# A change to a kernel

A Trainium2 kernel in raw Bass. Each change is traced through the code before it is run; then its result is given, and at the end why.

## The inputs

From the reference program:

~~~python
D_MODEL = 1024
BATCH = 1
SEQ = 1024
DEPTH = 1
CTX_LEN = 256
GRID_W = 64
D_MIX = D_MODEL
D_LRU = D_MIX // 2
LRU_BLOCKS = 8
LRU_BLOCK_W = D_LRU // LRU_BLOCKS
CONV_W = 4
LRU_C = 8.0
GLA_HEADS = 4
D_GLA_V = D_MIX - D_LRU
D_GLA_K = D_GLA_V // 2
GLA_DK = D_GLA_K // GLA_HEADS
GLA_DV = D_GLA_V // GLA_HEADS
GATE_RANK = 16
GATE_TAU = 16.0
GLA_CHUNK = 64
N_EXPERTS = 32
TOP_K = 4
D_EXPERT = D_MODEL
SWIGLU_LIMIT = 7.0
SWIGLU_ALPHA = 1.702
MOE_BLOCK = 128
N_MOD = 6
DEEPNORM_ALPHA = (2.0 * DEPTH) ** 0.25
DEEPNORM_BETA = (8.0 * DEPTH) ** -0.25
LN_EPS = 1e-5
RMS_EPS = 1e-6
SPLIT_SIZES = (D_LRU, D_LRU, D_GLA_K, D_GLA_K, D_GLA_V, D_GLA_V, GATE_RANK)
D_IN = sum(SPLIT_SIZES)
SPLIT_POINTS = tuple(sum(SPLIT_SIZES[:i + 1]) for i in range(len(SPLIT_SIZES) - 1))
kernel_name = "hymba_rglru_gla_moe_dit_layer"
f32 = jnp.float32
~~~

The reference program's inputs, by name, type and shape:

~~~text
x: float32 [1, 1024, 1024]
c: float32 [1, 1024]
ctx: float32 [1, 256, 1024]
c_ctx: float32 [1024]
w_ada: float32 [1, 1024, 6144]
b_ada: float32 [1, 6144]
w_in: float32 [1, 1024, 2576]
conv_w: float32 [1, 4, 512]
conv_b: float32 [1, 512]
lru_wa: float32 [1, 2, 8, 64, 64]
lru_ba: float32 [1, 2, 512]
lru_wx: float32 [1, 2, 8, 64, 64]
lru_bx: float32 [1, 2, 512]
lru_lam: float32 [1, 2, 512]
gla_wa: float32 [1, 2, 16, 256]
gla_ba: float32 [1, 2, 256]
gla_norm_g: float32 [1, 512]
w_out: float32 [1, 1024, 1024]
ln1_g: float32 [1, 1024]
ln1_b: float32 [1, 1024]
w_router: float32 [1, 1024, 32]
b_router: float32 [1, 32]
w_gate: float32 [1, 32, 1024, 1024]
b_gate: float32 [1, 32, 1024]
w_up: float32 [1, 32, 1024, 1024]
b_up: float32 [1, 32, 1024]
w_down: float32 [1, 32, 1024, 1024]
b_down: float32 [1, 32, 1024]
ln2_g: float32 [1, 1024]
ln2_b: float32 [1, 1024]
~~~

## The kernel

This version passes the check below. Parts that the changes do not touch are left out, as marked.

~~~python
import math
from contextlib import ExitStack
import concourse.bass as bass
from concourse import mybir
ALU = mybir.AluOpType
ACT = mybir.ActivationFunctionType
AX_X = mybir.AxisListType.X
F32 = mybir.dt.float32
I32 = mybir.dt.int32
U32 = mybir.dt.uint32
P = 128
BANK = 512
ds = bass.ds
class Chain:
    def __init__(self, eng, sem):
        self.eng, self.sem, self.n = eng, sem, 0
    def link(self, ins):
        self.n += 1
        ins.then_inc(self.sem, 1)
        self.eng.wait_ge(self.sem, self.n)
def layer(nc, x, c, ctx, c_ctx, w_ada, b_ada, w_in, conv_w, conv_b, lru_wa, lru_ba, lru_wx, lru_bx,
          lru_lam, gla_wa, gla_ba, gla_norm_g, w_out, ln1_g, ln1_b, w_router, b_router, w_gate,
          b_gate, w_up, b_up, w_down, b_down, ln2_g, ln2_b, out):
    SEQ, D = x.shape[1], x.shape[2]
# ... lines 25 to 28 left out
    KD = D // P
    NT, NTC = SEQ // P, CTX // P
    D_LRU = conv_w.shape[2]
    JL = D_LRU // P
# ... lines 33 to 38 left out
    NE, TOPK = w_router.shape[2], 4
# ... lines 40 to 42 left out
    HT, QR = 64, 32
    QW = D // 4
# ... lines 45 to 49 left out
    GUP, DNP = 8, 4
    NC = 8
    J_TYP, J_ORD, J_E, J_FIRST, J_LIVE, J_NJ, J_STORED, J_THREE = range(8)
    TROWS = OUTER * INNER + 4
# ... lines 54 to 60 left out
    with ctxs:
        def sb(name, shape, dt=F32):
            return ctxs.enter_context(nc.sbuf_tensor(name, shape, dt))
        def sem(name):
            return ctxs.enter_context(nc.semaphore(name))
        ident = sb("ident", [P, P])
# ... lines 67 to 76 left out
        tab = sb("tab", [1, NC * TROWS], I32)
# ... lines 78 to 81 left out
        def reg(off, *shape):
            n = 1
            for s in shape:
                n *= s
            assert off + n <= AW
            v = arena[:, off:off + n]
            if len(shape) == 2:
                v = v.rearrange("p (a b) -> p a b", a=shape[0])
            if len(shape) == 3:
                v = v.rearrange("p (a b c) -> p a b c", a=shape[0], b=shape[1])
            if len(shape) == 4:
                v = v.rearrange("p (a b c d) -> p a b c d", a=shape[0], b=shape[1], c=shape[2])
            return v
        O_YT, O_XL, O_QT, O_KT, O_V, O_AL, O_U, O_L, O_W, O_Z = (
            0, 8192, 13312, 15360, 17920, 23040, 24320, 34560, 39680, 42752)
        YT = reg(O_YT, KD, SEQ)
        XL = reg(O_XL, JL, L)
# ... lines 99 to 102 left out
        wada1 = [reg(off, 2, 4 * BANK) for off in (0, 4096, O_U, O_U + 4096)]
# ... lines 104 to 106 left out
        arow1 = ada_flat[:, 2048:2048 + BANK]
        prow = reg(O_L, P)
        xin = reg(O_QT, NT + NTC, D)
        uT = reg(O_U, KD, L)
        wv = reg(4096, KD, BANK)
# ... lines 112 to 114 left out
        lH = YT[:, 0:JL]
        gelu_ = reg(O_L + 4096, 2, BANK)
# ... lines 117 to 127 left out
        wout = reg(O_XL, KD, D)
        O_X1 = 24576
        X1 = reg(O_X1, NT, D)
        o = O_X1 + 8192
        xres = reg(o, 2, D); o += 2048
        ybuf = reg(o, 2, D); o += 2048
        h2b = reg(o, 2, D); o += 2048
# ... lines 135 to 140 stand in the diff
        OH = reg(o, NT, TOPK, NE); o += 1024
        Mx = reg(o, NT, NE); o += 256
        Mc = reg(o, NT, NE); o += 256
        lgt = reg(o, NT, NE); o += 256
# ... lines 145 to 148 left out
        iot = reg(o, NE); o += 32
        assert o <= AW
        o = O_X1 + 8192 + 2048
        tmpO = reg(o, NT, TOPK, NE); o += 1024
        Gx = reg(o, NT, NE); o += 256
        rt = reg(o, 16, NE); o += 512
# ... lines 155 to 158 left out
        assert o <= O_X1 + 8192 + 6144
        slot_is = reg(O_X1, NT, TOPK, P)
        job_is = reg(O_X1 + 4096, NT, TOPK, JOBS, 2)
# ... lines 162 to 180 left out
        tabc = small[:, 32:32 + NC].bitcast(I32)
# ... lines 182 to 189 left out
        ring = [reg(2048 * q, 2, D) for q in range(GUP + DNP)]
        o = O_X1 + 8192
        xg = reg(o, D); o += 1024
        xT = reg(o, KD, P); o += 1024
        gb = reg(o, D); o += 1024
        ub = reg(o, D); o += 1024
        sg = reg(o, D); o += 1024
        aT = reg(o, KD, P); o += 1024
        yb = reg(o, D); o += 1024
# ... lines 199 to 205 stand in the diff
        psall = ctxs.enter_context(nc.psum_tensor("psall", [P, 8 * BANK], F32))
        ps = [psall[:, i * BANK:(i + 1) * BANK] for i in range(8)]
        psG, psU = psall[:, 0:2 * BANK], psall[:, 2 * BANK:4 * BANK]
        psT, psY = psall[:, 4 * BANK:6 * BANK], psall[:, 6 * BANK:8 * BANK]
        FULL = [(0, P, 0, 0, D)]
        HALF = [(HT * j, HT * j + HT, 0, BANK * j, BANK) for j in range(2)]
        QUARTER = [(QR * j, QR * j + QR, BANK, QW * j, QW) for j in range(4)]
        JOB_KINDS = {4: (FULL, 0, D), 3: (HALF + QUARTER, 0, BANK + QW), 2: (HALF, 0, BANK), 1: (QUARTER, BANK, BANK + QW)}
        QUARTER_AT = {1: P - QR, 3: HT - QR}
# ... lines 215 to 239 left out
            sem("on_act"), sem("on_dve"), sem("on_turned"), sem("gla_done"))
        d_wout, d_ln1 = sem("d_wout"), sem("d_ln1")
        d_xres = [sem("d_xres0"), sem("d_xres1")]
        out_mm, y_gated, x1_ready, h2_ready, h2_stored, h2_turned, h2T_ready, logit_mm = (
# ... lines 244 to 249 stand in the diff
            sem("iota_ready"), sem("top_exp_in"), sem("top_exp"), sem("tab_stored"), sem("tab_ready"))
        tab_col, moe_clear = sem("tab_col"), sem("moe_clear")
# ... lines 252 to 258 stand in the diff
            sem("g_biased"), sem("sg_ready"), sem("u_clipped"), sem("ug_ready"), sem("act_ready"))
        act_turned, aT_act, aT_dve = sem("act_turned"), sem("aT_act"), sem("aT_dve")
        y_dve, y_stored, yq_stored, yb_free = sem("y_dve"), sem("y_stored"), sem("yq_stored"), sem("yb_free")
# ... lines 262 to 271 left out
        tiles = [("conv", j, j * P, P) for j in range(JL)]
# ... lines 273 to 275 left out
        tiles += [("gate", j, D_LRU + j * P, P) for j in range(JL)]
        tiles += [("g", j, CG + j * P, P) for j in range(HEADS)]
        for n, (kind, j, c0, w) in enumerate(tiles):
            if n == JL:
# ... lines 280 to 290 left out
        for lstep in range(2 * JL):
# ... lines 292 to 316 left out
        def half(ap):
# ... lines 318 to 325 left out
        def settle(eng):
            eng.sem_inc(settled, 1)
# ... lines 328 to 338 left out
        def _(sp):
# ... lines 340 to 355 left out
            for j in range(4):
                sp.dma_start(wada1[j], wada_v[:, 2 * j:2 * j + 2, 0:4 * BANK]).then_inc(d_wada[j], 16)
# ... lines 358 to 375 left out
            for d in range(2):
                for g, w in ((0, lru_wa), (1, lru_wx)):
                    for h in range(2):
                        q = (d * 2 + g) * JL
                        sp.dma_start(lruw[64 * h:64 * h + 64, q:q + JL, 64 * h:64 * h + 64],
# ... lines 381 to 383 left out
            sp.dma_start(ada_flat, b_ada[0:1, 2 * D:6 * D].partition_broadcast(P).rearrange("p a n -> p (a n)")).then_inc(d_bada, 16)
# ... lines 385 to 387 left out
            sp.dma_start(wv, win_v[:, :, CV:CV + BANK]).then_inc(d_wv, 16)
# ... lines 389 to 397 left out
            sp.dma_start(wout, w_out[0].rearrange("(k p) n -> p k n", p=P)).then_inc(d_wout, 16)
# ... lines 399 to 401 left out
            for i, v in enumerate((ln1_g, ln1_b)):
                sp.dma_start(ln1r[:, i], v.partition_broadcast(P).rearrange("p a n -> p (a n)")).then_inc(d_ln1, 16)
            sp.dma_start(wrt, w_router[0].rearrange("(k p) e -> p k e", p=P)).then_inc(d_rt, 16)
            sp.dma_start(brt, b_router.partition_broadcast(P).rearrange("p a n -> p (a n)")).then_inc(d_rt, 16)
            def gu_pieces(e, u):
                for q in range(GUP):
                    if u is not None:
                        sp.wait_ge(gu_used, GUP * u + (q + 1))
                    w_v = (w_gate, w_up)[q % 2][0].rearrange("e (q c p) n -> e q p c n", c=2, p=P)[:, q // 2]
                    sp.dma_start(ring[q], w_v[ds(e, 1)].rearrange("a p c n -> p (a c) n")).then_inc(d_gu[q], 16)
# ... lines 412 to 429 left out
            sp.dma_start(tab[0:1, :], tab_dram[0:TROWS].rearrange("a b -> (a b)").unsqueeze(0)).then_inc(tab_ready, 16)
            sp.wait_ge(tab_ready, 16)
            def dn_pieces(e, u):
                for q in range(DNP):
                    sp.wait_ge(dn_used, DNP * u + (q + 1))
# ... lines 435 to 444 stand in the diff
            bias_rows(0)
            with sp.Fori(0, OUTER) as o4:
                live = sp.value_load(tab[0:1, ds(o4 * (INNER * NC) + J_LIVE, 1)], min_val=0, max_val=1)
                with sp.If(live > 0):
                    with sp.Fori(0, INNER) as i4:
                        u = o4 * INNER + i4
                        nxt = sp.value_load(tab[0:1, ds(u * NC + (2 * NC + J_FIRST), 1)], min_val=0, max_val=1)
                        with sp.If(nxt > 0):
                            e = sp.value_load(tab[0:1, ds(u * NC + (2 * NC + J_E), 1)], min_val=0, max_val=NE - 1)
                            gu_pieces(e, u)
                            sp.wait_ge(gu_free, u + 2)
                            bias_rows(e)
                        now = sp.value_load(tab[0:1, ds(u * NC + (NC + J_FIRST), 1)], min_val=0, max_val=1)
                        with sp.If(now > 0):
                            ed = sp.value_load(tab[0:1, ds(u * NC + (NC + J_E), 1)], min_val=0, max_val=NE - 1)
# ... lines 460 to 462 left out
            njobs = sp.value_load(tab[0:1, J_NJ:J_NJ + 1], min_val=1, max_val=MAXJ)
            sp.wait_ge(dn_used, njobs * DNP + DNP)
            for i, v in enumerate((ln2_g, ln2_b)):
                sp.dma_start(ln2r[:, i], v.partition_broadcast(P).rearrange("p a n -> p (a n)")).then_inc(d_ln2, 16)
# ... lines 467 to 471 left out
                sp.dma_start(out[0, t * P:(t + 1) * P, :], fin[:, t]).then_inc(fin_stored, 16)
            sp.wait_ge(fin_stored, 16 * NT)
        def gate_up(pe, kind, u, order_, k0, k1):
# ... lines 475 to 529 stand in the diff
                    what(4)
                with eng.Else():
                    what(3)
                eng.nop()
            with eng.Else():
                with eng.If(t == 2):
                    what(2)
                with eng.If(t == 1):
                    what(1)
                eng.nop()
        def job_row(eng, regs, row):
            eng.reg_load(regs, tab[0:1, ds(row * NC, len(regs))])
        def typ_of(eng, reg):
            return eng.snap(reg, min_val=0, max_val=4)
        def ord_of(eng, reg, bounded):
            eng.reg_alu(bounded, reg, 16, ALU.max)
            return eng.snap(bounded, min_val=16, max_val=16 * NE)
        def turn(pe, src, n, first=0):
            for k in range(first, n):
                mm = pe.transpose(psT[:, k * P:(k + 1) * P], src[:, k * P:(k + 1) * P], ident[:, :])
            return mm
        @block.tensor
        def _(pe):
            pe.wait_ge(const_ready, 1)
            pe.wait_ge(d_par, 16 * 10)
            pe.transpose(ps[0][:, 0:NPAR], prow[0:NPAR, :], ident[0:NPAR, 0:NPAR]).then_inc(par_turned, 1)
            pe.wait_ge(cs_ready, 1)
            for k in range(KD):
                if k % 2 == 0:
                    pe.wait_ge(d_wada[k // 2], 16)
                for j in range(4):
                    mm = pe.matmul(ps[1][32 * j:32 * j + 2, :], csil[:, k, :], wada1[k // 2][:, k % 2, j * BANK:(j + 1) * BANK],
                                   start=(k == 0), stop=(k == KD - 1), skip_group_check=True)
            mm.then_inc(ada_used, 1)
            def turn_ada():
                pe.wait_ge(arow1_ready, 4)
                for q in range(2 * KD):
                    j, m = q // 4, q % 4
                    r = slice(32 * j, 32 * j + 2)
                    mm = pe.transpose(ps[j][:, 2 * m:2 * m + 2], arow1[r, m * P:(m + 1) * P], ident[r, r])
                mm.then_inc(arow1_out, 1)
            n = 0
            for grp, (t0, t1) in enumerate(((0, 4), (4, 8), (8, 10))):
                pe.wait_ge(d_x[grp], 16)
                for k in range(KD):
# ... lines 575 to 578 left out
                    for i, t in enumerate(range(t0, t1)):
                        mm = pe.transpose(ps[4 + n % 4][:, i * P:(i + 1) * P], xin[:, t, k * P:(k + 1) * P], ident[:, :])
# ... lines 581 to 584 left out
            def decay_logits(pr, d):
# ... lines 586 to 589 left out
                else:
                    pe.wait_ge(adarow_done, NADA)
                    pe.wait_ge(lru_sig, 12 * JL)
# ... lines 593 to 597 left out
            for what, i in plan:
# ... lines 599 to 611 left out
                if what == "ada":
# ... lines 613 to 617 left out
                    pe.wait_ge(lru_sig, min(3 * i + 3, 12 * JL))
# ... lines 619 to 677 left out
            def outputs(pr, T):
# ... lines 679 to 681 left out
                for h in range(2):
                    for d in range(2):
                        pe.matmul(o_at(T, h), gSc[:, T % 2, h, d, :],
                                  V[:, T, (2 * pr + h) * DV:(2 * pr + h + 1) * DV], start=(d == 0), stop=False,
                                  skip_group_check=True)
                for d in range(2):
                    for c, h in ((0, 0), (1, 1), (0, 1), (1, 0)):
                        ch = 2 * T + c
                        mm = pe.matmul(o_at(T, h)[64 * c:64 * c + 64], gQ[pr][64 * h:64 * h + 64, d, ch * CH:(ch + 1) * CH],
                                       gS[64 * h:64 * h + 64, d, slot(order[d].index(ch)), :], start=False,
                                       stop=(d == 1), skip_group_check=True)
# ... lines 693 to 700 left out
            def turn_outputs(pr):
                for T in range(NT):
# ... lines 703 to 705 left out
                    for h in range(2):
                        mm = pe.transpose(o_at(T, h), gN[:, T, h, :], ident[:, :])
# ... lines 708 to 726 left out
            def ranks(T):
                pe.wait_ge(sel_ready, T + 1)
                if T:
                    pe.matmul(ps[7][:, T * NE:(T + 1) * NE], ones[:, :], Mc[:, T - 1, :], start=True, stop=False,
# ... lines 731 to 743 stand in the diff
                        mm = pe.matmul(ps[2 * (t % 2) + s][:, :], YT[:, k, t * P:(t + 1) * P],
                                       wout[:, k, s * BANK:(s + 1) * BANK], start=False, stop=(k == KD - 1))
                    mm.then_inc(out_mm, 1)
            def turn_rows(T):
                pe.wait_ge(h2_ready, T + 1)
                if T >= 1:
                    pe.wait_ge(h2T_ready, 2 * T)
                for k in range(KD):
                    mm = pe.transpose(ps[4 + k // 4][:, (k % 4) * P:(k % 4 + 1) * P],
# ... lines 753 to 776 stand in the diff
                if t < NT:
                    out_gla(t)
# ... lines 779 to 785 stand in the diff
            pe.matmul(ps[7][:, NT * NE:(NT + 1) * NE], ones[:, :], Mc[:, NT - 1, :], start=True, stop=True,
                      skip_group_check=True).then_inc(rank_mm, 1)
            for T in range(NT):
# ... lines 789 to 795 left out
            for parts, h, r in ((HALF, 1, HT), (QUARTER, 2, QUARTER_AT[1]), (QUARTER, 3, QUARTER_AT[3])):
                for p0, p1, _, _, _ in parts:
                    mm = pe.matmul(ps[1][p0:p1, 2 * JOBS * (h - 1):2 * JOBS * h], ident[:, r:r + p1 - p0],
                                   rows2[:, 0, :, :].rearrange("p j a -> p (j a)"), start=True, stop=True,
                                   skip_group_check=True)
# ... lines 801 to 810 left out
            with pe.Fori(0, OUTER) as o4:
                with pe.If(typ_of(pe, typ_p) + typ_of(pe, typ_c) > 0):
                    with pe.Fori(0, INNER) as i4:
# ... lines 814 to 817 left out
                        with pe.If(tp > 0):
# ... lines 819 to 824 left out
                        with pe.If(typ_of(pe, typ_n) > 0):
# ... lines 826 to 834 left out
        def _(act):
# ... lines 836 to 841 left out
            for j in (0, 2):
                act.copy(arow1[32 * j:32 * j + 2, :], ps[1][32 * j:32 * j + 2, :]).then_inc(arow1_ready, 1)
# ... lines 844 to 873 left out
            for what, i in plan:
                if what == "z":
                    if i == 0:
                        act.wait_ge(lru_done, 2 * JL)
# ... lines 878 to 887 left out
                if what in ("gate_r", "gate_i"):
# ... lines 889 to 895 left out
                    for b, (s0, s1) in enumerate(segs_all):
                        act.wait_ge(lru_mm, 3 * (2 * i + g) + b + 1)
                        act.activation((lB, lC)[g][:, s0:s1], ps[JB + b][:, 0:s1 - s0], ACT.Sigmoid,
                                       bias=par[:, (C_BA, C_BX)[g] + d * JL + j:(C_BA, C_BX)[g] + d * JL + j + 1]).then_inc(lru_sig, 1)
                elif what == "decay":
                    j, d = i // 2, i % 2
                    act.wait_ge(lru_sig, 6 * i + 6)
                    act.activation(lA, lB, ACT.Exp, scale=cl[:, d * JL + j:d * JL + j + 1]).then_inc(lru_exp, 1)
                    act.wait_ge(lru_exp, 2 * i + 1)
                    act.activation(lB, lB, ACT.Tanh, scale=ncl[:, d * JL + j:d * JL + j + 1]).then_inc(lru_exp, 1)
# ... lines 906 to 908 left out
                else:
                    kind, j, seg, n = jobs[i]
                    src = ps[i % JB]
                    if kind == "conv":
# ... lines 913 to 916 left out
                        act.activation(to, of, ACT.Identity,
                                       bias=par[:, C_CONVB + j:C_CONVB + j + 1],
                                       scale=par[:, C_CONVW + 2 * JL + j:C_CONVW + 2 * JL + j + 1]).then_inc(conv_started, 1)
                    elif by_act[i]:
                        act.wait_ge(proj_done, i + 1)
                        if kind == "v":
                            act.copy(V[:, j, :], src[:, :]).then_inc(proj_act, 1)
                        elif kind == "gate":
                            ng = 2 * j + seg[0] // BANK
                            act.wait_ge(lru_done, 2 * JL)
# ... lines 927 to 929 left out
                        else:
                            act.activation(grid_half(YT[:, JL + j], seg), half(src), ACT.Silu).then_inc(proj_act, 1)
            def keys_out(pr):
                for g, (bank, group) in enumerate(KEY_GROUPS):
# ... lines 934 to 936 left out
                    for d in sorted({d for d, _ in group}):
                        c = [i for i, (e, _) in enumerate(group) if e == d]
                        t = [group[i][1] for i in c]
                        mm = act.copy(gKT[:, d, t[0]:t[-1] + 1, :],
# ... lines 941 to 985 left out
            for T in range(NT):
# ... lines 987 to 989 left out
                act.activation(xacc[:, T % 2], X1[:, T], ACT.Copy, scale=ALPHA).then_inc(x_scaled, 1)
                if T + 1 < NT:
                    std(T + 1)
# ... lines 993 to 1000 stand in the diff
            act.wait_ge(x_swapped, 1)
            act.copy(xT.rearrange("p k n -> p (k n)"), psT).then_inc(xT_ready, 1)
            act.wait_ge(tab_ready, 16)
# ... lines 1004 to 1007 left out
            with act.Fori(0, OUTER) as o4:
                with act.If(typ_of(act, typ_p) + typ_of(act, typ_c) > 0):
                    with act.Fori(0, INNER) as i4:
                        u = o4 * INNER + i4
                        with act.If(typ_of(act, typ_p) > 0):
                            act.wait_ge(act_turned, u + 1)
                            act.copy(aT[:, 0:4].rearrange("p k n -> p (k n)"), ps[4]).then_inc(aT_act, 1)
                        with act.If(typ_of(act, typ_n) > 0):
                            act.wait_ge(x_swapped, u + 2)
                            act.copy(xT.rearrange("p k n -> p (k n)"), psT).then_inc(xT_ready, 1)
                        with act.Else():
                            act.nop().then_inc(xT_ready, 1)
                        with act.If(typ_of(act, typ_c) > 0):
# ... lines 1021 to 1029 left out
            def row_mean(T):
                act.wait_ge(row_mid, 2 * T - 1)
                act.activation(ln_neg[:, T:T + 1], ln_sum[:, T:T + 1], ACT.Copy, scale=-1.0 / D).then_inc(row_mid, 1)
# ... lines 1033 to 1036 left out
            def row_std(T):
                act.wait_ge(row_sq, T)
                act.activation(ln_std[:, T:T + 1], ln_sq[:, T:T + 1], ACT.Sqrt, scale=1.0 / D, bias=eps_ln[:, :]).then_inc(std_ready, 1)
# ... lines 1040 to 1051 left out
        def _(dve):
# ... lines 1053 to 1127 left out
            for what, i in plan:
# ... lines 1129 to 1147 left out
                if what == "z":
                    if i == 0:
                        dve.wait_ge(lru_done, 2 * JL)
# ... lines 1151 to 1186 left out
                if kind == "gate":
                    dve.wait_ge(proj_act, freed[i][1])
                    yh = grid_half(YT[:, j], seg)
                    dve.tensor_tensor(yh, yh, half(gelu_[:, (2 * j + seg[0] // BANK) % 2]), ALU.mult).then_inc(gated, 1)
# ... lines 1191 to 1225 left out
            dve.wait_ge(gated, 2 * JL)
# ... lines 1227 to 1256 left out
            def gate_outputs(pr):
                for T in range(NT):
                    dve.wait_ge(on_turned, NT * pr + 4 * (T // 4) + 4)
                    for h in range(2):
                        H = 2 * pr + h
                        yv = YT[:, JL + H].rearrange("p (r w) -> p w r", w=GRID_W)[:, 8 * T:8 * T + 8, :]
# ... lines 1263 to 1287 left out
            for T in range(NT):
                dve.tensor_scalar(gN[:, T, 1, :], o_at(T, 1),
                                  rr[:, 2 * T + 1:2 * T + 2], None, ALU.mult).then_inc(on_dve, 1)
# ... lines 1291 to 1296 stand in the diff
                    link(dve.bn_stats(st[:, 6 * s:6 * s + 6], v[:, s * BANK:(s + 1) * BANK]))
                link(dve.bn_aggr(mv, st))
                dve.nop().then_inc(var_ready, 1)
# ... lines 1300 to 1302 left out
            def select(T):
                dve.wait_ge(logit_mm, T + 1)
                dve.tensor_tensor(lgt[:, T], ps[6][:, 0:NE], brt, ALU.add).then_inc(lgt_read, 1)
# ... lines 1306 to 1309 left out
                link(dve.tensor_tensor(OH[:, T], iot.unsqueeze(1).to_broadcast([P, TOPK, NE]),
                                       ixf[:, T, 0:TOPK].unsqueeze(2).to_broadcast([P, TOPK, NE]), ALU.is_equal))
                link(dve.tensor_reduce(Mx[:, T], OH[:, T].rearrange("p k e -> p e k"), AX_X, ALU.add))
# ... lines 1313 to 1317 left out
            for t in range(NT):
# ... lines 1319 to 1329 left out
                for s in range(2):
                    q = slice(s * BANK, (s + 1) * BANK)
# ... lines 1332 to 1407 left out
            link(dve.tensor_reduce(U[:, 1:2], r(T0), AX_X, ALU.add))
            link(dve.tensor_scalar(r(T0), iot, U[:, 1:2], None, ALU.is_equal))
            for i, src in enumerate((JS, PAD, IO, I3)):
                link(dve.tensor_tensor(r(T1), r(T0), r(src), ALU.mult))
                link(dve.tensor_reduce(U[:, 3 + i:4 + i], r(T1), AX_X, ALU.add))
            link(dve.tensor_tensor(U[:, 12:13], uf, U[:, 3:4], ALU.subtract))
            link(dve.tensor_tensor(U[:, 7:8], uf, r(IJ)[:, NE - 1:NE], ALU.is_lt))
# ... lines 1415 to 1420 left out
            link(dve.tensor_scalar(tabc[:, J_E:J_E + 1], U[:, 1:2], float(NE - 1), None, ALU.min))
            link(dve.tensor_scalar(tabc[:, J_ORD:J_ORD + 1], U[:, 5:6], 1.0, 16.0, ALU.max, ALU.mult))
            link(dve.tensor_tensor(tabc[:, J_FIRST:J_FIRST + 1], U[:, 11:12], U[:, 8:9], ALU.mult))
            link(dve.tensor_copy(tabc[:, J_LIVE:J_LIVE + 1], U[:, 7:8]))
            link(dve.tensor_copy(tabc[:, J_NJ:J_NJ + 1], r(IJ)[:, NE - 1:NE]))
# ... lines 1426 to 1434 left out
            for h in range(2):
                q = slice(HT * h, HT * h + HT)
                link(dve.tensor_scalar(ids[q, 1], ids[q, 1], 2.0, float(h), ALU.mult, ALU.add))
            for h in range(4):
                q = slice(QR * h, QR * h + QR)
# ... lines 1440 to 1442 left out
            def weigh(u, kind, order_):
                parts, lo, hi = JOB_KINDS[kind]
                dve.wait_ge(y_dve, u + 1)
                if kind > 1:
                    mm = dve.tensor_copy(wcol, row_w[:, 0 if kind == 4 else 1, ds(u, 1)])
                if kind in (1, 3):
# ... lines 1449 to 1455 stand in the diff
                mm.then_inc(y_biased, 1)
                dve.wait_ge(w_now, u + 1)
                dve.wait_ge(y_biased, u + 2)
# ... lines 1459 to 1461 left out
                                                  in1=adarow[p0:p1, 3, b:b + n], op0=ALU.mult, op1=ALU.mult)
                mm.then_inc(y_dve, 1)
            def swiglu(u, kind):
# ... lines 1465 to 1471 stand in the diff
                for p0, p1, c, b, n in parts:
                    mm = dve.scalar_tensor_tensor(out=ub[p0:p1, c:c + n], in0=psU[p0:p1, c:c + n], scalar=1.0,
                                                  in1=ebias[p0:p1, 1, b:b + n], op0=ALU.add, op1=ALU.add)
                mm.then_inc(gu_free, 1)
                w = slice(lo, hi)
                dve.wait_ge(gu_free, u + 2)
# ... lines 1478 to 1490 left out
            dve.nop().then_inc(y_biased, 2)
            dve.nop().then_inc(w_now, 1)
            dve.nop().then_inc(gu_free, 1)
# ... lines 1494 to 1498 left out
            with dve.Fori(0, OUTER) as o4:
                with dve.If(typ_of(dve, typ_p) + typ_of(dve, typ_c) > 0):
                    with dve.Fori(0, INNER) as i4:
                        u = o4 * INNER + i4
                        tp = typ_of(dve, typ_p)
                        with dve.If(tp > 0):
                            dve.wait_ge(act_turned, u + 1)
                            dve.tensor_copy(aT[:, 4:8].rearrange("p k n -> p (k n)"), ps[5]).then_inc(aT_dve, 1)
                        job_row(dve, [typ_n, ord_n], u + 2)
                        order_ = ord_of(dve, ord_c, wait_c)
                        by_kind(dve, typ_of(dve, typ_c), lambda kind: swiglu(u, kind))
                        with dve.If(tp > 0):
# ... lines 1511 to 1518 left out
            for s in range(2):
                link(dve.bn_stats(st[:, 6 * s:6 * s + 6], fin[:, 0, s * BANK:(s + 1) * BANK]))
# ... lines 1521 to 1533 left out
        def _(pool):
# ... lines 1535 to 1561 left out
            for t in range(NT):
                pool.wait_ge(x1_ready, t + 1)
                if t == 0:
                    pool.iota(tokid, pattern=[[P, NT], [0, TOPK]], base=0, channel_multiplier=1).then_inc(iota_ready, 1)
                    pool.iota(ioti2, pattern=[[1, NE]], base=0, channel_multiplier=0).then_inc(iota_ready, 1)
# ... lines 1567 to 1576 left out
            def gather(col, n):
                pool.tensor_copy(gidx.bitcast(I32), tok_g[:, col]).then_inc(gidx_ready, 1)
                pool.wait_ge(gidx_ready, n)
                settle(pool)
                pool.indirect_dma_start(out=xg, out_offset=None, in_=h2_dram,
                                        in_offset=bass.IndirectOffsetOnAxis(ap=gidx, axis=0)).then_inc(xg_ready, 16)
            def scatter(u, kind):
                if kind > 1:
                    mm = pool.tensor_copy(sidx.bitcast(I32), tok_f[:, 0 if kind == 4 else 1, ds(u, 1)])
                if kind in (1, 3):
                    mm = pool.tensor_copy(sidxq.bitcast(I32), tok_f[:, 2 if kind == 1 else 3, ds(u, 1)])
                mm.then_inc(sidx_ready, 1)
                pool.wait_ge(sidx_ready, u + 1)
                settle(pool)
# ... lines 1591 to 1595 left out
                if kind == 4:
                    add_rows(sidx, slice(0, D), 1).then_inc(y_stored, 16)
                if kind == 3:
                    done = pool.value_load(tab[0:1, ds(u * NC + J_THREE, 1)], min_val=16, max_val=16 * NE)
                    add_rows(sidxq, slice(BANK, BANK + QW), 4).then_inc(yq_stored, 16)
                    pool.wait_ge(yq_stored, done)
                    settle(pool)
                if kind in (2, 3):
                    add_rows(sidx, slice(0, BANK), 2).then_inc(y_stored, 16)
                if kind == 1:
                    add_rows(sidxq, slice(BANK, BANK + QW), 4).then_inc(y_stored, 16)
            pool.wait_ge(moe_clear, 1)
            gather(slice(1, 2), 1)
            pool.wait_ge(moe_clear, 2)
            pool.wait_ge(tab_ready, 16)
            for b in range(2):
                pool.wait_ge(x_stored[b], 8 * NT)
            pool.nop().then_inc(dn_used, DNP)
            pool.nop().then_inc(yb_free, 1)
# ... lines 1615 to 1626 stand in the diff
                    with pool.Fori(0, INNER) as i4:
                        u = o4 * INNER + i4
                        t2 = pool.value_load(tab[0:1, ds(u * NC + (3 * NC + J_TYP), 1)], min_val=0, max_val=4)
                        with pool.If(t2 > 0):
# ... lines 1631 to 1643 stand in the diff
                                stored = pool.value_load(tab[0:1, ds(u * NC + J_STORED, 1)], min_val=16, max_val=16 * P)
                                pool.wait_ge(y_stored, stored)
                                settle(pool)
                            pool.nop().then_inc(yb_free, 1)
                            pool.wait_ge(y_dve, u + 2)
# ... lines 1649 to 1661 stand in the diff
        'lru_lam', 'gla_wa', 'gla_ba', 'gla_norm_g', 'w_out', 'ln1_g', 'ln1_b', 'w_router', 'b_router', 'w_gate',
        'b_gate', 'w_up', 'b_up', 'w_down', 'b_down', 'ln2_g', 'ln2_b']
def kernel(**inputs):
    import numpy as _np
# ... lines 1666 to 1678 left out
~~~

## The check

Each version is built for the chip and then run in the instruction-level simulator with its race detector on. The run must end, and the outputs must be finite and agree with the reference within bounds. A version can fail by a data race, a semaphore race, a deadlock, NaN or inf, wrong values, a read of memory that it has not written, or a refusal by the build. The simulator fills memory that was never written with NaN and refuses most reads of bytes that still belong to an earlier tile.

## Change 1, to the kernel above

~~~diff
--- before.py
+++ after.py
@@ -135,6 +135,7 @@
         h2T = reg(o, KD, P); o += 1024
         ln1r = reg(o, 2, D); o += 2048
         wrt = reg(o, KD, NE); o += 256
+        lgT, esum = reg(o, P), reg(o + P, NE)
         o += 2048
         O_RT = o
         o = O_X1 + 18432
@@ -199,7 +200,6 @@
         ebias = reg(o, 3, D); o += 3072
         assert o <= AW
         xacc = reg(16384, 2, D)
-        brow = reg(O_X1, 3 * D)[0:1, :]
         fin = reg(0, NT, D)
         ln2r = reg(8192, 2, D)
         lnx = reg(10240, 2, D)
@@ -244,6 +244,7 @@
             sem("out_mm"), sem("y_gated"), sem("x1_ready"), sem("h2_ready"), [sem("h2_stored0"), sem("h2_stored1")],
             sem("h2_turned"), sem("h2T_ready"), sem("logit_mm"))
         d_rt, sel_ready, rank_mm, lgt_read = sem("d_rt"), sem("sel_ready"), sem("rank_mm"), sem("lgt_read")
+        part_mm, part_ready = sem("part_mm"), sem("part_ready")
         list_in, list_mm, list_ready, half_mm = sem("list_in"), sem("list_mm"), sem("list_ready"), sem("half_mm")
         x_scaled, x_stored = sem("x_scaled"), [sem("x_stored0"), sem("x_stored1")]
         iota_ready, top_exp_in, top_exp, tab_stored, tab_ready = (
@@ -252,7 +253,7 @@
         y_biased, w_now = sem("y_biased"), sem("w_now")
         d_gu = [sem(f"d_gu{q}") for q in range(GUP)]
         d_dn = [sem(f"d_dn{q}") for q in range(DNP)]
-        d_bias, d_bdn, bias_spread, bdn_spread = sem("d_bias"), sem("d_bdn"), sem("bias_spread"), sem("bdn_spread")
+        d_bias, d_bdn = sem("d_bias"), sem("d_bdn")
         gu_used, dn_used, gu_free = sem("gu_used"), sem("dn_used"), sem("gu_free")
         xg_ready, x_swapped, xT_ready = sem("xg_ready"), sem("x_swapped"), sem("xT_ready")
         g_biased, sg_ready, u_clipped, ug_ready, act_ready = (
@@ -435,10 +436,10 @@
                     w_v = w_down[0].rearrange("e (q c p) n -> e q p c n", c=2, p=P)[:, q]
                     sp.dma_start(ring[GUP + q], w_v[ds(e, 1)].rearrange("a p c n -> p (a c) n")).then_inc(d_dn[q], 16)
                 sp.wait_ge(y_biased, u + 2)
-                sp.dma_start(brow[:, 2 * D:3 * D], b_down[0][ds(e, 1)]).then_inc(d_bdn, 16)
+                sp.dma_start(ebias[:, 2], b_down[0][ds(e, 1)].partition_broadcast(P).rearrange("p a n -> p (a n)")).then_inc(d_bdn, 16)
             def bias_rows(e):
                 for g, b_v in enumerate((b_gate, b_up)):
-                    sp.dma_start(brow[:, g * D:(g + 1) * D], b_v[0][ds(e, 1)]).then_inc(d_bias, 16)
+                    sp.dma_start(ebias[:, g], b_v[0][ds(e, 1)].partition_broadcast(P).rearrange("p a n -> p (a n)")).then_inc(d_bias, 16)
             for b in range(2):
                 sp.wait_ge(x_stored[b], 8 * NT)
             sp.wait_ge(moe_clear, 1)
@@ -475,55 +476,59 @@
             if k0 == 0:
                 pe.wait_ge(xT_ready, u + 1)
                 pe.wait_ge(gu_free, u + 1)
-            for k in range(k0, k1):
-                for g in range(2):
-                    q = 2 * (k // 2) + g
-                    if k % 2 == 0:
-                        pe.wait_ge(d_gu[q], order_)
-                        if kind < 4:
-                            settle(pe)
-                    w = ring[q][:, k % 2]
-                    if kind == 4:
-                        for s in range(2):
-                            mm = pe.matmul(ps[2 * g + s], xT[:, k, :], w[:, s * BANK:(s + 1) * BANK],
-                                           start=(k == 0), stop=(k == KD - 1))
-                    if kind in (2, 3):
-                        for j in range(2):
-                            mm = pe.matmul(ps[2 * g][HT * j:HT * j + HT, :], xT[:, k, HT:P], w[:, j * BANK:(j + 1) * BANK],
-                                           start=(k == 0), stop=(k == KD - 1), skip_group_check=True)
-                    if kind in (1, 3):
-                        r = slice(QUARTER_AT[kind], QUARTER_AT[kind] + QR)
-                        for j in range(4):
-                            mm = pe.matmul(ps[2 * g + 1][QR * j:QR * j + QR, 0:QW], xT[:, k, r], w[:, j * QW:(j + 1) * QW],
-                                           start=(k == 0), stop=(k == KD - 1), skip_group_check=True)
-                    if k % 2:
-                        mm.then_inc(gu_used, 1)
+            sweeps = {4: ("full",), 3: ("half", "quarter"), 2: ("half",), 1: ("quarter",)}[kind]
+            for sweep in sweeps:
+                for k in range(k0, k1):
+                    for g in range(2):
+                        q = 2 * (k // 2) + g
+                        if k % 2 == 0 and sweep == sweeps[0]:
+                            pe.wait_ge(d_gu[q], order_)
+                            if kind < 4:
+                                settle(pe)
+                        w = ring[q][:, k % 2]
+                        if sweep == "full":
+                            for s in range(2):
+                                mm = pe.matmul(ps[2 * g + s], xT[:, k, :], w[:, s * BANK:(s + 1) * BANK],
+                                               start=(k == 0), stop=(k == KD - 1))
+                        if sweep == "half":
+                            for j in range(2):
+                                mm = pe.matmul(ps[2 * g][HT * j:HT * j + HT, :], xT[:, k, HT:P], w[:, j * BANK:(j + 1) * BANK],
+                                               start=(k == 0), stop=(k == KD - 1), skip_group_check=True)
+                        if sweep == "quarter":
+                            r = slice(QUARTER_AT[kind], QUARTER_AT[kind] + QR)
+                            for j in range(4):
+                                mm = pe.matmul(ps[2 * g + 1][QR * j:QR * j + QR, 0:QW], xT[:, k, r], w[:, j * QW:(j + 1) * QW],
+                                               start=(k == 0), stop=(k == KD - 1), skip_group_check=True)
+                        if k % 2 and sweep == sweeps[-1]:
+                            mm.then_inc(gu_used, 1)
         def down(pe, kind, u, order_):
             pe.wait_ge(aT_act, u + 1)
             pe.wait_ge(aT_dve, u + 1)
             pe.wait_ge(y_biased, u + 1)
-            for k in range(KD):
-                if k % 2 == 0:
-                    pe.wait_ge(d_dn[k // 2], order_)
-                    if kind < 4:
-                        settle(pe)
-                w = ring[GUP + k // 2][:, k % 2]
-                if kind == 4:
-                    for s in range(2):
-                        mm = pe.matmul(ps[6 + s], aT[:, k, :], w[:, s * BANK:(s + 1) * BANK],
-                                       start=(k == 0), stop=(k == KD - 1))
-                if kind in (2, 3):
-                    for j in range(2):
-                        mm = pe.matmul(ps[6][HT * j:HT * j + HT, :], aT[:, k % 4, HT * (k // 4):HT * (k // 4) + HT],
-                                       w[:, j * BANK:(j + 1) * BANK],
-                                       start=(k == 0), stop=(k == KD - 1), skip_group_check=True)
-                if kind in (1, 3):
-                    for j in range(4):
-                        mm = pe.matmul(ps[7][QR * j:QR * j + QR, 0:QW], aT[:, 4 + k % 2, QR * (k // 2):QR * (k // 2) + QR],
-                                       w[:, j * QW:(j + 1) * QW],
-                                       start=(k == 0), stop=(k == KD - 1), skip_group_check=True)
-                if k % 2:
-                    mm.then_inc(dn_used, 1)
+            sweeps = {4: ("full",), 3: ("half", "quarter"), 2: ("half",), 1: ("quarter",)}[kind]
+            for sweep in sweeps:
+                for k in range(KD):
+                    if k % 2 == 0 and sweep == sweeps[0]:
+                        pe.wait_ge(d_dn[k // 2], order_)
+                        if kind < 4:
+                            settle(pe)
+                    w = ring[GUP + k // 2][:, k % 2]
+                    if sweep == "full":
+                        for s in range(2):
+                            mm = pe.matmul(ps[6 + s], aT[:, k, :], w[:, s * BANK:(s + 1) * BANK],
+                                           start=(k == 0), stop=(k == KD - 1))
+                    if sweep == "half":
+                        for j in range(2):
+                            mm = pe.matmul(ps[6][HT * j:HT * j + HT, :], aT[:, k % 4, HT * (k // 4):HT * (k // 4) + HT],
+                                           w[:, j * BANK:(j + 1) * BANK],
+                                           start=(k == 0), stop=(k == KD - 1), skip_group_check=True)
+                    if sweep == "quarter":
+                        for j in range(4):
+                            mm = pe.matmul(ps[7][QR * j:QR * j + QR, 0:QW], aT[:, 4 + k % 2, QR * (k // 2):QR * (k // 2) + QR],
+                                           w[:, j * QW:(j + 1) * QW],
+                                           start=(k == 0), stop=(k == KD - 1), skip_group_check=True)
+                    if k % 2 and sweep == sweeps[-1]:
+                        mm.then_inc(dn_used, 1)
         def by_kind(eng, t, what):
             with eng.If(t > 2):
                 with eng.If(t > 3):
@@ -731,13 +736,12 @@
                               skip_group_check=True)
                 pe.matmul(ps[7][:, T * NE:(T + 1) * NE], tri[:, :], Mx[:, T, :], start=(T == 0), stop=True,
                           skip_group_check=True).then_inc(rank_mm, 1)
-            def out_lru(t):
-                if t >= 2:
+            def out_lru(t, half_):
+                if t >= 2 and half_ == 0:
                     pe.wait_ge(y_gated, 2 * (t - 1))
-                for s in range(2):
-                    for k in range(JL):
-                        pe.matmul(ps[2 * (t % 2) + s][:, :], YT[:, k, t * P:(t + 1) * P],
-                                  wout[:, k, s * BANK:(s + 1) * BANK], start=(k == 0), stop=False)
+                for k in range(JL):
+                    pe.matmul(ps[2 * (t % 2) + half_][:, :], YT[:, k, t * P:(t + 1) * P],
+                              wout[:, k, half_ * BANK:(half_ + 1) * BANK], start=(k == 0), stop=False)
             def out_gla(t):
                 for s in range(2):
                     for k in range(JL, KD):
@@ -753,24 +757,31 @@
                                       h2b[:, T % 2, k * P:(k + 1) * P], ident[:, :])
                     if k % 4 == 3:
                         mm.then_inc(h2_turned, 1)
-            def logits(T):
+            def logit_parts(T):
                 if T == 0:
                     pe.wait_ge(d_rt, 32)
                 pe.wait_ge(h2T_ready, 2 * T + 2)
                 if T >= 1:
                     pe.wait_ge(lgt_read, T)
-                for k in range(KD):
-                    mm = pe.matmul(ps[6][:, 0:NE], h2T[:, k, :], wrt[:, k, :],
-                                   start=(k == 0), stop=(k == KD - 1))
-                mm.then_inc(logit_mm, 1)
+                for b in range(2):
+                    for j in range(4):
+                        k = 4 * b + j
+                        mm = pe.matmul(ps[6][NE * j:NE * j + NE, P:2 * P], wrt[:, k, :], h2T[:, k, :],
+                                       start=(b == 0), stop=(b == 1), skip_group_check=True)
+                mm.then_inc(part_mm, 1)
+            def logits(T):
+                pe.wait_ge(part_ready, T + 1)
+                pe.matmul(ps[6][:, 0:NE], lgT, esum, start=True, stop=True, skip_group_check=True).then_inc(logit_mm, 1)
                 if T >= 1:
                     ranks(T - 1)
             pe.wait_ge(sc_ready, 4 * NT)
             pe.wait_ge(gated, 2 * JL)
             pe.wait_ge(d_wout, 16)
-            out_lru(0)
+            for half_ in range(2):
+                out_lru(0, half_)
             turn_outputs(1)
-            out_lru(1)
+            for half_ in range(2):
+                out_lru(1, half_)
             pe.wait_ge(gla_done, 32)
             pe.wait_ge(gla_done, 4)
             for t in range(NT + 1):
@@ -779,7 +790,11 @@
                 if t >= 1:
                     turn_rows(t - 1)
                 if t + 2 < NT:
-                    out_lru(t + 2)
+                    out_lru(t + 2, 0)
+                if t >= 1:
+                    logit_parts(t - 1)
+                if t + 2 < NT:
+                    out_lru(t + 2, 1)
                 if t >= 1:
                     logits(t - 1)
             ranks(NT - 1)
@@ -993,8 +1008,12 @@
                 for b in range(2):
                     act.wait_ge(h2_turned, 2 * T + b + 1)
                     if b == 0 and T:
-                        act.wait_ge(logit_mm, T)
+                        act.wait_ge(part_mm, T)
                     act.copy(h2T[:, 4 * b:4 * b + 4, :], ps[4 + b][:, :].rearrange("p (a b) -> p a b", b=P)).then_inc(h2T_ready, 1)
+                act.wait_ge(part_mm, T + 1)
+                if T:
+                    act.wait_ge(logit_mm, T)
+                act.copy(lgT, ps[6][:, P:2 * P]).then_inc(part_ready, 1)
             act.wait_ge(top_exp_in, 1)
             act.activation(ev, ev, ACT.Exp).then_inc(top_exp, 1)
             act.nop().then_inc(aT_act, 1)
@@ -1291,6 +1310,7 @@
             gate_outputs(1)
             dve.wait_ge(gla_done, 32)
             dve.wait_ge(adarow_done, NADA + 1)
+            link(dve.tensor_reduce(esum, ident[:, :].rearrange("p (j e) -> p e j", j=4), AX_X, ALU.add))
             nstat = [0]
             def stats(v):
                 for s in range(2):
@@ -1449,7 +1469,7 @@
                     mm = dve.tensor_copy(wcolq, row_w[:, 2 if kind == 1 else 3, ds(u, 1)])
                 mm.then_inc(w_now, 1)
                 dve.wait_ge(dn_used, u * DNP + DNP)
-                dve.wait_ge(bdn_spread, order_)
+                dve.wait_ge(d_bdn, order_)
                 dve.wait_ge(yb_free, u + 1)
                 for p0, p1, c, b, n in parts:
                     mm = dve.tensor_tensor(yb[p0:p1, c:c + n], psY[p0:p1, c:c + n], ebias[p0:p1, 2, b:b + n], ALU.add)
@@ -1465,7 +1485,7 @@
                 parts, lo, hi = JOB_KINDS[kind]
                 s7 = 1.0 / (1.0 + math.exp(-SWIGLU * LIMIT))
                 dve.wait_ge(gu_used, u * GUP + GUP)
-                dve.wait_ge(bias_spread, order_)
+                dve.wait_ge(d_bias, order_ * 2)
                 for p0, p1, c, b, n in parts:
                     mm = dve.tensor_tensor(gb[p0:p1, c:c + n], psG[p0:p1, c:c + n], ebias[p0:p1, 0, b:b + n], ALU.add)
                 mm.then_inc(g_biased, 1)
@@ -1615,12 +1635,6 @@
             pool.nop().then_inc(sidx_ready, 1)
             pool.wait_ge(x_swapped, 1)
             gather(slice(2, 3), 2)
-            def spread_rows():
-                pool.partition_broadcast(ebias[:, 0:2].rearrange("p a n -> p (a n)"), brow[:, 0:2 * D]).then_inc(bias_spread, 16)
-            def spread_down():
-                pool.partition_broadcast(ebias[:, 2], brow[:, 2 * D:3 * D]).then_inc(bdn_spread, 16)
-            pool.wait_ge(d_bias, 32)
-            spread_rows()
             with pool.Fori(0, OUTER) as o4:
                 live = pool.value_load(tab[0:1, ds(o4 * (INNER * NC) + J_LIVE, 1)], min_val=0, max_val=1)
                 with pool.If(live > 0):
@@ -1631,13 +1645,6 @@
                             pool.wait_ge(x_swapped, u + 2)
                             settle(pool)
                             gather(ds(u + 3, 1), u + 3)
-                        nxt = pool.value_load(tab[0:1, ds(u * NC + (2 * NC + J_FIRST), 1)], min_val=0, max_val=1)
-                        with pool.If(nxt > 0):
-                            ordn = pool.value_load(tab[0:1, ds(u * NC + (2 * NC + J_ORD), 1)], min_val=16, max_val=16 * NE)
-                            pool.wait_ge(gu_free, u + 2)
-                            pool.wait_ge(d_bias, ordn * 2)
-                            settle(pool)
-                            spread_rows()
                         tp = pool.value_load(tab[0:1, ds(u * NC + J_TYP, 1)], min_val=0, max_val=4)
                         with pool.If(tp > 0):
                             with pool.If(u > 1):
@@ -1649,13 +1656,6 @@
                             settle(pool)
                             by_kind(pool, tp, lambda kind: scatter(u, kind))
                             pool.nop()
-                        now = pool.value_load(tab[0:1, ds(u * NC + (NC + J_FIRST), 1)], min_val=0, max_val=1)
-                        with pool.If(now > 0):
-                            ordc = pool.value_load(tab[0:1, ds(u * NC + (NC + J_ORD), 1)], min_val=16, max_val=16 * NE)
-                            pool.wait_ge(y_biased, u + 2)
-                            pool.wait_ge(d_bdn, ordc)
-                            settle(pool)
-                            spread_down()
                         pool.nop()
                     pool.nop()
 _INS = ['x', 'c', 'ctx', 'c_ctx', 'w_ada', 'b_ada', 'w_in', 'conv_w', 'conv_b', 'lru_wa', 'lru_ba', 'lru_wx', 'lru_bx',
~~~

### Trace

1. Hunks in order.
 - Layout: `lgT, esum = reg(o, P), reg(o + P, NE)` inside the 2048-word skip after `wrt`; `brow` removed.
 - Semaphores: `part_mm`, `part_ready` added; `bias_spread`, `bdn_spread` removed.
 - SP: bias rows go straight to `ebias` by broadcast DMA.
 - PE: `gate_up` and `down` run in sweeps; `out_lru` takes a half; `logits` is split into `logit_parts` (bank 6, columns 128:256) and one matmul with `esum`; loop order changes.
 - ACT: the `h2T` wait becomes `part_mm`; a `lgT` copy is added.
 - DVE: an `esum` reduce; waits on `d_bdn` and `d_bias`.
 - Pool: both spreads and their waits removed.

2. Addresses. After `h2b`, `o` is 24576+8192+6144 = 38912. `h2T` takes 38912–39936, `ln1r` 39936–41984, `wrt` 41984–42240, `lgT` 42240–42368, `esum` 42368–42400. `OH` starts at 24576+18432 = 43008, so the new tiles end below it. In the MoE layout, seven 1024-word tiles from 32768 end at 39936, and `ebias` is 39936–43008. It covers `ln1r`, `wrt`, `lgT` and `esum`, which makes the timing of its first write matter.

3. `esum` arithmetic. `ident` seen as `p (j e) -> p e j` with j=4, e=32 and reduced over X gives 1 where p mod 32 = e. `lgT[32j+e, token]` holds the sum of k=j and k=4+j. The matmul `lgT.T @ esum` sums the four j, so all eight k are counted once. The shapes [128,128] and [128,32] are legal TensorE operands, and the reduce is an SBUF-to-SBUF DVE operation.

4. Is `esum` written before its first read and without trampling live GLA data? DVE issues it through `link`, after `gate_outputs(1)` (which waits `on_turned` for every tile), `gla_done` 32 and `adarow_done`. PE reads it in `logits(0)` after `part_ready` 1, behind `h2T_ready`, `h2_turned` and `h2_ready`; that chain needs X1, which DVE's following loop produces. The read is ordered. The earlier occupants of 42368 sit on lines left out, so only the GLA waits support that side.

5. PSUM bits in bank 6. Each part writes M=32 at partition 32j, columns 128–255, with `start=(b == 0)`. The Trainium skill's PSUM page gives the clear as the bank times the quadrants written; four j mean four separate quadrants. The b=1 matmuls then add in their own quadrants. `logits` clears the whole bank only after the parts are finished and copied out. The next parts restart with start. No open group is cleared.

6. Bank 6 between engines. T=0: parts, `part_mm`=1, ACT copies, `part_ready`=1, PE writes `[:, 0:32]`, `logit_mm`=1, DVE reads, `lgt_read`=1. T=1: parts wait `lgt_read` 1, and PE has already passed `part_ready` 1, so neither reader is active. ACT at T=1 waits `part_mm` 2 and `logit_mm` 1, so `lgT` has been consumed. T=7 repeats it with 8, 8 and 7. Reuse of `h2T` is covered by `part_mm` T, which fires on the last part matmul. No collision.

7. Can the new ACT wait deadlock? At the end of iteration T, ACT waits `part_mm` T+1. PE reaches it at loop t=T+1 after `out_lru(T+3, 0)`, which waits `y_gated` 2(T+2), tiles 0 to T+1. ACT has already called `std(T+1)`, whose input is that tile's variance, computed after its gating. Parts also wait `lgt_read` T, from `select(T-1)`. Must DVE first obtain something ACT does later, such as `std(T+2)`? In the old order PE ran `logits(T)`, with the same `lgt_read` wait, before `out_gla(T+2)`, so `select(T-1)` had to lie ahead of DVE's need for tile T+2's product. Only std values up to T+1 can precede it, and ACT has issued those. At T=6, `t + 2 < NT` is false for t=7 and no `out_lru` wait exists. The cycle does not form, subject to DVE's loop body on left-out lines.

8. `out_lru` halves. For t=2, half 0 waits `y_gated` 2, and half 1 follows in PE order. Banks 2·(t%2)+half stay separate from bank 6, so interposed parts disturb nothing.

9. Sweeps, kind 3. `half` runs all of k0..k1 with the `d_gu` waits, then `quarter` reads the same ring pieces without repeating them; the data has landed already. Increments come only in the last sweep, at odd k for g=0 then g=1, so q order and the total of 8 hold. `mm` is the last reader of the piece, since TensorE matmuls complete in program order. `down` gives four `dn_used` likewise. SP loads a row's pieces one iteration earlier, so holding releases until the second sweep blocks nothing that sweep needs. Kinds 4, 2 and 1 have one sweep, unchanged in effect.

10. Bias DMA counts. `bias_rows` adds 32 per expert; DVE waits `order_ * 2` = 32·ordinal, so the first needs 32 and the second 64. `d_bdn` adds 16 against `order_`. Full counts are awaited, as the DMA page demands. The next pair is issued only after `gu_free` u+2, which comes after the swiglu's wait for the earlier pair, so no later increment can complete an earlier count.

11. Overwrite of `ebias` during reads. For row 2, SP waits `y_biased` u+2: it starts at 2 with no weigh at u=0, so weigh(u)'s bias add, its only read of `ebias`, is done. These are the removed Pool waits, and SP kept its own copies.

12. First write of `ebias`. Pool formerly came after `moe_clear` 2; SP comes after `tab_ready`, `x_stored` and `moe_clear` 1. `ebias[:, 0:2]` replaces exactly `ln1r`, whose readers precede h2, the logits, the ranks and hence the table. `ebias[:, 2]` additionally waits `y_biased` 2, set by DVE's later nop, and PE's last read of `lgT` and `esum` precedes select and the table. Part of what lies between `moe_clear` 1 and 2 is left out; no printed tile in 39936–41984 besides `ebias` is live then.

13. Pool removal. Gathers still wait `x_swapped` and scatters `y_dve`; no remaining Pool line uses `ebias` or the removed semaphores. The source form `partition_broadcast(P).rearrange("p a n -> p (a n)")` fits the [1, D] expert slice.

14. No step reaches a failure. The riskiest access is SP's first broadcast into `ebias` over `ln1r`; `sp.wait_ge(tab_ready, 16)` with `sp.wait_ge(moe_clear, 1)` closes it. The residue of doubt is the unseen aliases and DVE's loop body. The forecast is a pass.

Verdict before the run: it passes the check (chance of passing: 79 in 100).

### Result

The version passed the check. It also gave the right result on a Trainium2 chip.

## Why change 1 passed

A near version failed with a data race:

~~~text
PsumBankConflict: PSUM bank conflict (core 0): PE WRITE(psall) and the earlier DVE READ(psall) both use PSUM bank 6, partitions 0-31, and nothing orders them: the earlier instruction is DVE instruction #614 and engine PE is only synchronized with DVE instructions through #613.
Prior Instruction I-4954 : DVE TensorTensor wait:S[logit_mm]>=7 out=[dt.float32@arena_set+44736:[[45056, 128], [1, 32]]] in=[dt.float32@psall_set+3072:[[4096, 128], [1, 32]], dt.float32@lruw_set+640:[[2048, 128], [1, 32]]] op=AluOpType.add  update:S[lgt_read]++1
[cut]
~~~

From that version to this one:

~~~diff
--- before.py
+++ after.py
@@ -762,4 +762,6 @@
                     pe.wait_ge(d_rt, 32)
                 pe.wait_ge(h2T_ready, 2 * T + 2)
+                if T >= 1:
+                    pe.wait_ge(lgt_read, T)
                 for b in range(2):
                     for j in range(4):
@@ -770,6 +772,4 @@
             def logits(T):
                 pe.wait_ge(part_ready, T + 1)
-                if T >= 1:
-                    pe.wait_ge(lgt_read, T)
                 pe.matmul(ps[6][:, 0:NE], lgT, esum, start=True, stop=True, skip_group_check=True).then_inc(logit_mm, 1)
                 if T >= 1:
~~~

The easiest place to break is bank 6. The new partial logits go to `ps[6][NE * j:NE * j + NE, P:2 * P]`, while DVE's `select` still reads the previous tile's logits from `ps[6][:, 0:NE]`. The columns are disjoint, but bank and partitions are shared. The Trainium skill's PSUM page and the checker's message agree that this pair must be ordered.

In this version `logit_parts(T)` waits `lgt_read` T before its first matmul, and `lgt_read` is incremented by the very DVE add that reads the bank. `logits(T)` follows on PE, so it needs no second wait.

The near version placed the wait in `logits(T)`, after the parts. There `h2T_ready` was the parts' last wait, and at T=7 ACT's copies say nothing of `select(6)`. The message names the pair's DVE side: the add that waited `logit_mm` 7, which is `select(6)`, reading 32 columns. The conflicting PE write is likely the j=0 part of T=7, on partitions 0-31. PE was synchronized with DVE only through #613, one instruction short of the add, #614. Moving the wait ahead of the parts supplies exactly that edge. The near version on a chip: not run.

The trace in hindsight. The forecast was right. Step 6 decided it: "parts wait `lgt_read` 1, and PE has already passed `part_ready` 1", with 8, 8 and 7 at T=7. That is the wait whose later placement failed in the near version. Step 14 ranked the `ebias` broadcast as riskiest; the near version broke in bank 6, which step 6 had closed. Steps 4, 7 and 12 leaned on left-out lines (earlier occupants of the words, DVE's tile loop, the span between the two `moe_clear` values); the passing check and the chip run settle these doubts for this input.

To carry over. When a new matmul output is put in free columns of a PSUM bank and quadrant that another engine still reads, check that the wait covering that reader stands before the first matmul into that bank and quadrant, not merely before the one that reuses the same columns.
